# A change to a kernel

A Trainium2 kernel in raw Bass. Each change is traced through the code before it is run; then its result is given, and at the end why.

## The inputs

From the reference program:

~~~python
D_MODEL = 1024
BATCH = 1
SEQ = 512
DEPTH = 1
RET_HEADS = 4
RET_QK_DIM = 128
RET_V_DIM = 256
RET_CHUNK = 128
RET_QK_WIDTH = RET_HEADS * RET_QK_DIM
RET_V_WIDTH = RET_HEADS * RET_V_DIM
ROPE_BASE = 10000.0
SGU_GROUPS = 4
SGU_GROUP_DIM = 256
SGU_CHUNK = 128
SGU_WIDTH = SGU_GROUPS * SGU_GROUP_DIM
IN_WIDTHS = (RET_QK_WIDTH, RET_QK_WIDTH, RET_V_WIDTH, RET_V_WIDTH, SGU_WIDTH, SGU_WIDTH, D_MODEL, D_MODEL)
IN_WIDTH = 7168
IN_SPLITS = (512, 1024, 2048, 3072, 4096, 5120, 6144)
PEER_HEADS = 8
PEER_N_KEYS = 128
PEER_N_EXPERTS = PEER_N_KEYS * PEER_N_KEYS
PEER_KEY_DIM = 256
PEER_HALF = PEER_KEY_DIM // 2
PEER_TOPK = 16
PEER_TOKEN_BLOCK = 128
N_MOD = 6
EPS = 1e-6
_first_inputs = first_inputs
_narrow_inputs = first_inputs
CHUNK = 64
GDN_HEADS = 4
GDN_DK = 128
GDN_DV = 128
CONV_W = 4
GLA_HEADS = 4
GLA_DK = 64
GLA_DV = 128
GLA_RANK = 16
GLA_NORMALIZER = 16.0
HGRN_HEADS = 4
HGRN_EXPAND = 128
HGRN_DV = 128
LB_FLOOR = 1e-30
N_EXPERTS = 16
N_GROUPS = 4
def setup_inputs(seed=0):
    out = dict(first_inputs(seed))
    for name, value in second_inputs(seed + 1).items():
        if name != "x":
            out[name + "_2"] = value
    for name, value in third_inputs(seed + 2).items():
        if name != "x":
            out[name + "_3"] = value
    return out
def setup_inputs(seed=0):
    import zlib
    import numpy as np
    out = dict(_drawn_inputs(seed))
    spreads = {}
    factors = {}
    for name, (base, spread) in spreads.items():
        noise = np.random.default_rng([zlib.crc32(name.encode()), seed]).standard_normal(out[name].shape)
        drawn = base * np.exp(spread * noise) if base else spread * noise
        out[name] = __import__('jax').numpy.asarray(drawn.astype(out[name].dtype))
    for name, factor in factors.items():
        out[name] = (out[name] * factor).astype(out[name].dtype)
    return out
~~~

## The kernel

This version passes the check below. Parts that the changes do not touch are left out, as marked.

~~~python
from collections import namedtuple
from contextlib import ExitStack, contextmanager
from itertools import count
import numpy as np
import concourse.bass as bass
from concourse import mybir
F32 = mybir.dt.float32
U32 = mybir.dt.uint32
F32R = mybir.dt.float32r
ACT = mybir.ActivationFunctionType
ALU = mybir.AluOpType
AX = mybir.AxisListType
P = 128
SEQ = 512
NT = SEQ // P
D = 1024
KD = D // P
BANK = 512
# ... lines 19 to 22 left out
PIECE = KD // 2 * BANK
SLOTS = 4
# ... lines 25 to 28 left out
def stage(nc, name, *signals):
    sems = [nc.alloc_semaphore(f"{name}_{s}") for s in signals]
    clear_retired(nc)
    with nc.Block(no_gpsimd_drain=True) as block:
        yield (block, *sems)
    RETIRED.extend(sems)
# ... lines 35 to 39 left out
def buffers(nc, **shapes):
    with ExitStack() as ctx:
        made = []
        for name, shape in shapes.items():
            shape, dtype = (shape, F32) if isinstance(shape, list) else shape
            made.append(place(nc, ctx, f"{name}_{next(NUMBERS)}", shape, dtype))
        yield made
# ... lines 47 to 54 left out
    half = cut.shape[1] // 2
# ... lines 56 to 58 left out
        c, half = divmod(core.loaded, 2)
# ... lines 60 to 66 left out
def weights(core, half, p, k, n):
    return [piece(part, half, p, k, n) for part in (core.high, core.low)]
def take(core, name, number):
    first = core.taken
# ... lines 71 to 73 left out
def plan_splits(core, end):
    start, core.splits = core.splits, min(end, 2 * len(core.plan))
    return start
def split(nc, dve, whole, high, low):
# ... lines 78 to 80 left out
def split_piece(nc, core, dve, c, half, cols=PIECE):
    if isinstance(c, int):
        if c >= len(core.plan):
            return
        cols = core.plan[c][1][half].shape[1] * core.plan[c][1][half].shape[2]
    dve.wait_ge(core.landed[half], 16 * (c + 1))
    if not isinstance(c, int) or c > 0:
        if half == 0:
            dve.wait_ge(core.used, c)
        else:
            dve.wait_ge(core.products, QUARTERS * c)
    split(nc, dve, core.raw[:, half, 0:cols], core.high[:, half, 0:cols], core.low[:, half, 0:cols]).then_inc(core.split[half], 1)
def cast_piece(nc, core, act, c, half):
    cols = core.plan[c][1][half].shape[1] * core.plan[c][1][half].shape[2]
    act.wait_ge(core.landed[half], 16 * (c + 1))
    if half == 0:
        act.wait_ge(core.used, c)
    else:
        act.wait_ge(core.products, QUARTERS * c)
    return nc.scalar.copy(core.high[:, half, 0:cols], core.raw[:, half, 0:cols])
def low_piece(nc, core, dve, c, half, cast, number):
    cols = core.plan[c][1][half].shape[1] * core.plan[c][1][half].shape[2]
    dve.wait_ge(cast, number)
    nc.vector.tensor_tensor(core.low[:, half, 0:cols], core.raw[:, half, 0:cols], core.high[:, half, 0:cols].bitcast(F32), ALU.subtract).then_inc(core.split[half], 1)
# ... lines 105 to 107 left out
def product(nc, out, a, b, start, stop):
    nc.tensor.matmul(out, a[0], b[0], start=start, stop=False)
    nc.tensor.matmul(out, a[0], b[1], start=False, stop=False)
    return nc.tensor.matmul(out, a[1], b[0], start=False, stop=stop)
def two_parts(buf):
    return buf[:, 0], buf[:, 1]
def halves(parts, *index):
    return [part[(slice(None),) + index] for part in parts]
# ... lines 116 to 118 left out
        with eng.Fori(0, loops) as i:
            for u in range(2):
                yield 2 * i + u, (first + u) // 2 + i, (first + u) % 2, first + u + 2 * i
    for j in range(2 * loops, number):
        c = first + j
        yield j, c // 2, c % 2, c
# ... lines 125 to 131 stand in the diff
    idle = lambda turn, odd: turn - (base + (base % 2 != odd)) // 2 + 1
    bank = lambda odd, t: core.ps[:, 4 * odd + t, :]
    aside_signals, aside_pool, aside_dve, aside_act, aside_pe = aside if aside is not None else ((), None, None, None, None)
    lines_first = aside is not None and aside_pe is None and aside_act is None
    after_signals, after_pe, after_act = after if after is not None else ((), None, None)
    with stage(nc, name, "free0", "free1", "convolved", "loaded", "first_run", "var_ready", "root_ready", *aside_signals, *after_signals) as (
# ... lines 138 to 144 left out
        if beside is not None:
            @block.gpsimd
            def _(pool):
                beside[0](pool, var_ready, root_ready)
        @block.sync
        def _(sp):
            for dst, src in loads:
                sp.dma_start(dst, src).then_inc(loaded, 16)
            load_ahead(core, sp, core.splits + 2)
        @block.tensor
        def _(pe):
            if aside_pe is not None:
# ... lines 157 to 162 stand in the diff
                        p, k2, width = core.plan[first][1][half].shape
                        w = weights(core, half, p, k2, width)
                        rows = isinstance(layout, list)
                        count = len(layout) if rows else NT
                        for t in range(count):
                            for k in range(k2):
                                kk = half * k2 + k
                                x = halves(xT, kk, slice(None))
# ... lines 171 to 178 left out
                            if half == 1:
                                mm.then_inc(core.products, QUARTERS - t if t == count - 1 else 1)
                        if half == 0:
                            mm.then_inc(core.used, 1)
            if after_pe is not None:
                pe.wait_ge(free[base % 2], 3)
                after_pe(pe, lambda n: bank(base % 2, n), *after_sems)
        @block.vector
        def _(dve):
            dve.sem_inc(free[base % 2], 1)
            if aside_pe is None:
                dve.sem_inc(free[1 - base % 2], 1)
            split_first(nc, core, dve, start, base)
            if loads:
                dve.wait_ge(loaded, 16 * len(loads))
            if beside is not None and len(runs) == 1:
                beside[1](dve, var_ready, root_ready)
            steps = aside_dve(dve, *aside_sems) if aside is not None and aside_pe is None else iter(())
            if aside_pe is not None:
                steps = aside_dve(lambda t: bank(1 - base % 2, t))(dve, *aside_sems)
                advance(steps, 1)
                dve.drain().then_inc(free[1 - base % 2], 1)
            for n, ((_, number, _, how), first) in enumerate(zip(runs, firsts)):
                if beside is not None and n == 1:
                    dve.wait_ge(first_run, 1)
                    beside[1](dve, var_ready, root_ready)
                for j, _, odd, c in pairs(dve, first, number):
                    def convolve_tile(t):
                        dve.wait_ge(core.products, QUARTERS * c + t + 1)
# ... lines 208 to 216 stand in the diff
                        for t in range(NT - 1):
# ... lines 218 to 224 stand in the diff
                        continue
                    for t in range(NT):
                        psum, dest = bank(odd, t), how[-1](t, j)
                        dve.wait_ge(core.products, QUARTERS * c + t + 1)
                        if how[0] == "axpy":
                            done = nc.vector.scalar_tensor_tensor(dest, dest, how[1], psum, ALU.mult, ALU.add)
                        elif how[0] == "mul":
# ... lines 232 to 242 left out
        def _(act):
            convs = 0
            steps = aside_act(act, *aside_sems) if aside_act is not None else iter(())
            for (_, number, layout, how), first in zip(runs, firsts):
# ... lines 247 to 249 left out
                for j, _, odd, c in pairs(act, first, number):
                    count = len(layout) if rows else NT
                    for t in range(count):
                        if how[0] == "conv":
# ... lines 254 to 257 left out
                            if after_act is not None and j == number - 1 and t >= NT - 2:
                                after_act(act, t - NT + 2, lambda n: core.ps[:, 4 * (base % 2) + 2 * n:4 * (base % 2) + 2 * n + 2, :], *after_sems)
                            continue
                        act.wait_ge(core.products, QUARTERS * c + (QUARTERS if t == count - 1 else t + 1))
# ... lines 262 to 285 left out
        self.signals, self.tables, self.loads = signals, tables, loads
# ... lines 287 to 289 left out
        self.steps, self.done = part(eng, *sems) if part is not None else iter(()), 0
    def until(self, number):
        advance(self.steps, number - self.done)
        self.done = max(self.done, number)
# ... lines 294 to 296 left out
def turning(nc, core, y, yT, pair):
    bank = lambda n: core.ps[:, pair[n // 2 % 2] + n % 2, :]
    view = lambda n: bank(n).rearrange("p (f t) -> p f t", f=4)
    mine = lambda t: (2 * t, 2 * t + 1)
    def turn(pe, t, turned, cleared):
        if t >= 2:
            pe.wait_ge(cleared, 2 * t - 2)
        for n in mine(t):
            for q in range(4):
                f = 4 * (n % 2) + q
                mm = nc.tensor.transpose(bank(n)[:, q * P:(q + 1) * P], y[:, t, f * P:(f + 1) * P], core.ident[:])
            mm.then_inc(turned, 1)
    def copy(act, t, turned, copied):
        for n in mine(t):
            act.wait_ge(turned, n + 1)
            nc.scalar.copy(yT[0][transposed_bank(KD, n)], view(n)).then_inc(copied, 1)
# ... lines 313 to 319 left out
def project_along(nc, core, name, xT, runs, banks, side, kt=KD):
    firsts = [take(core, r[0], r[1]) for r in runs]
    chunks = [(first + j, j, run) for run, first in zip(runs, firsts) for j in range(run[1])]
    base = firsts[0]
    start = plan_splits(core, 2 * core.taken + 1)
    bank = lambda n: core.ps[:, banks[n % len(banks)], :]
    paired = PAIRED if len(banks) > 1 else [(t, half) for t in range(NT) for half in range(2)]
    stashing = any(run[3][0] == "stash" for run in runs)
    with stage(nc, name, "freed", *[f"stashed{n}" for n in range(NT if stashing else 0)], "evacuated", "cast", "loaded", *side.signals) as (block, freed, *sems):
        stashed, evacuated, cast, sems = sems[0:NT if stashing else 0], sems[NT if stashing else 0], sems[(NT if stashing else 0) + 1], sems[(NT if stashing else 0) + 2:]
# ... lines 330 to 414 left out
        done = nc.vector.scalar_tensor_tensor(out[:, back:], u[:, 0:SEQ - back], tap(width - 1 - back), out[:, back:], ALU.mult, ALU.add)
    return done
def columns(buf):
    return lambda t, j: buf[:, t, bass.ds(j * BANK, BANK)]
# ... lines 419 to 423 left out
def transpose_tile(nc, core, t, nf, src, transposed):
    groups = nf // 4
    for half in range(groups):
        bank = (groups * t + half) % 8
        for q in range(4):
            f = 4 * half + q
            mm = nc.tensor.transpose(core.ps[:, bank, q * P:(q + 1) * P], src[:, t, f * P:(f + 1) * P], core.ident[:])
        mm.then_inc(transposed, 1)
def transposed_bank(nf, n):
    t, half = divmod(n, nf // 4)
    return (slice(None), slice(4 * half, 4 * half + 4), slice(t * P, (t + 1) * P))
def transposed_view(core, n):
    return core.ps[:, n % 8, :].rearrange("p (f t) -> p f t", f=4)
def copy_transposed(nc, core, act, nf, dst, transposed, copied=None):
    for n in range(NT * nf // 4):
        act.wait_ge(transposed, n + 1)
        done = nc.scalar.copy(dst[transposed_bank(nf, n)], transposed_view(core, n))
        if copied is not None:
            done.then_inc(copied, 1)
def rest_of_transposed(nc, core, dve, nf, parts, copied):
    for n in range(NT * nf // 4):
        at = transposed_bank(nf, n)
        dve.wait_ge(copied, n + 1)
        nc.vector.tensor_tensor(parts[1][at], transposed_view(core, n), parts[0][at].bitcast(F32), ALU.subtract)
def transpose(nc, core, name, src, dst, nf=KD):
    with stage(nc, name, "transposed", "copied") as (block, transposed, copied):
        @block.tensor
        def _(pe):
            for t in range(NT):
                transpose_tile(nc, core, t, nf, src, transposed)
        @block.scalar
        def _(act):
            copy_transposed(nc, core, act, nf, dst[0], transposed, copied)
        @block.vector
        def _(dve):
            rest_of_transposed(nc, core, dve, nf, dst, copied)
def row_stats(nc, core, dve, src, mv, width, groups, first=0):
# ... lines 461 to 474 left out
def inverse_root(nc, core, pool, v, eps, ready, done, number=0):
# ... lines 476 to 479 left out
def norm(nc, core, name, src, dst, dstT, eps, rms, gain, shift, rows=()):
    with stage(nc, name, "rows_loaded", "var_ready", "root_ready", "scaled_ready", "centred", "gained", "normed", "transposed", "copied") as (
            block, rows_loaded, var_ready, root_ready, scaled_ready, centred, gained, normed, transposed, copied):
        mv = core.mv[:, 0:NT, :]
# ... lines 484 to 538 left out
def closing(nc, core, name, src, yT, how, x, h, eps, rms, gain, shift, loads=(), rows=()):
    first = take(core, name, 2)
    start = plan_splits(core, 2 * core.taken + 1)
    bank = lambda t, j: core.ps[:, 4 * j + t, :]
    view = lambda b: core.ps[:, b, :].rearrange("p (f t) -> p f t", f=4)
    turned_bank = lambda t, half: 4 + 2 * (t % 2) + half
    normed_bank = lambda t, half: 2 * t + half
    part = lambda t, j: x[:, t, j * BANK:(j + 1) * BANK]
    mv = core.mv[:, 0:NT, :]
    with stage(nc, name, "loaded", "rows_loaded", "turned", "raised", "lowered", "summed", "var_ready", "root_ready", "cast", "normed", "transposed", "copied") as (
# ... lines 549 to 558 left out
            def turn(t):
                if t >= 2:
                    pe.wait_ge(lowered, 2 * t - 2)
                for half in range(2):
                    for q in range(4):
                        f = 4 * half + q
                        mm = nc.tensor.transpose(core.ps[:, turned_bank(t, half), q * P:(q + 1) * P], src[:, t, f * P:(f + 1) * P], core.ident[:])
                    mm.then_inc(turned, 1)
# ... lines 567 to 631 left out
        def _(dve):
# ... lines 633 to 678 left out
            if loads:
                dve.wait_ge(loaded, 16 * len(loads))
# ... lines 681 to 703 left out
            if first + 2 < len(core.plan):
                low_piece(nc, core, dve, first + 2, 0, cast, 2)
# ... lines 706 to 708 left out
RET_QK_DIM = 128
SGU_GROUPS, SGU_DIM = 4, 256
ADA_LINE = 2 * D
def ada_lines(d, part, k):
    return d["w_ada"][0][k * P:(k + 1) * P, part * ADA_LINE:(part + 1) * ADA_LINE]
def add_lines(nc, dve, rows, line, c):
# ... lines 715 to 730 stand in the diff
            for k in range(KD):
# ... lines 732 to 738 stand in the diff
        def _(pool):
            nc.gpsimd.memset(mod[:, 0:2, :], 0.0).then_inc(zeroed, 1)
            nc.gpsimd.memset(mod[:, 2:6, :], 0.0).then_inc(zeroed, 1)
            for t in range(NT):
                pool.wait_ge(squared, t + 1)
                nc.gpsimd.tensor_scalar(mv[:, t:t + 1, 1:2], mv[:, t:t + 1, 1:2], 1.0 / D, 1e-6, ALU.mult, ALU.add).then_inc(root_ready, 1)
                pool.wait_ge(root_ready, 2 * t + 1)
# ... lines 746 to 822 stand in the diff
    signals = ("ada_used", "ada_landed0", "ada_landed1")
    def pool_part(pool, used, *landed):
        for n, (part, k) in enumerate(lines):
            if n >= 2:
                pool.wait_ge(used, n - 1)
            pool.dma_start(ring[:, n % 2, :], ada_lines(d, part, k)).then_inc(landed[n % 2], 16)
    def dve_part(dve, used, *landed):
        for n, (part, k) in enumerate(lines):
            dve.wait_ge(landed[n % 2], 16 * (n // 2 + 1))
            rows = mod[:, 2 * part:2 * part + 2, :].rearrange("p a f -> p (a f)")
            add_lines(nc, dve, rows, ring[:, n % 2, :], c_col[:, k:k + 1]).then_inc(used, 1)
            yield
    return signals, pool_part, dve_part, None, None
# ... lines 836 to 838 left out
def retention(nc, core, d, mod, qk, v, rot, qkT, y, cosine, sine):
    H = RET_HEADS
    ra, rb, weights = core.row_b[:, 0:512], core.row_b[:, 512:1024], core.tmp
    decay = rot[:, :, 0:SEQ]
    rows = mod[:, 2:6, :].rearrange("p a f -> p (a f)")
    turned_bank = lambda n: core.ps[:, 4 + n % 2, :]
    loads = [(cosine[:], d["const_cos"]), (sine[:], d["const_sin"])]
# ... lines 846 to 849 left out
    def pe_part(pe, loaded, rotated, transposed, moved, spread, cleared, decay_loaded, scored, weighted, summed, copied):
        def spread_rows(n):
            for q in (2 * n, 2 * n + 1):
                if q >= 4:
                    pe.wait_ge(cleared, q - 3)
                nc.tensor.matmul(core.ps[:, q % 4, :], core.ones[:], rows[:, q * BANK:(q + 1) * BANK], start=True, stop=True).then_inc(spread, 1)
        def turn(t):
            pe.wait_ge(rotated, t + 1)
            if t:
                pe.wait_ge(moved, 2 * t)
            for n in (2 * t, 2 * t + 1):
                for q in range(4):
                    f = 4 * (n % 2) + q
                    mm = nc.tensor.transpose(turned_bank(n)[:, q * P:(q + 1) * P], rot[:, t, f * P:(f + 1) * P], core.ident[:])
                mm.then_inc(transposed, 1)
        def score(h):
            if h == 0:
                pe.wait_ge(cleared, 8)
                pe.wait_ge(moved, 2 * NT)
# ... lines 869 to 937 left out
    def act_part(act, loaded, rotated, transposed, moved, spread, cleared, decay_loaded, scored, weighted, summed, copied):
# ... lines 939 to 942 left out
        def move(t):
            for n in (2 * t, 2 * t + 1):
                act.wait_ge(transposed, n + 1)
                nc.scalar.copy(qkT[transposed_bank(KD, n)], turned_bank(n).rearrange("p (f t) -> p f t", f=4)).then_inc(moved, 1)
# ... lines 947 to 970 left out
def retention_features(nc, core, d, mod, y, gate, yT):
    n = NT * RET_HEADS
    mv = core.mv[:, 0:n, :]
    turn, copy, rest = turning(nc, core, y, yT, (4, 6))
    loads = [(core.row_a[:], d["ret_gn_g"][0, :].partition_broadcast(P)), (core.row_b[:], d["norm2_g"][0, :].partition_broadcast(P))]
    part = lambda g: y[:, g // RET_HEADS, (g % RET_HEADS) * RET_DV:(g % RET_HEADS + 1) * RET_DV]
# ... lines 977 to 1014 left out
def spatial(nc, core, d, u, gates, yT, mixer, mixer_b):
    mv = core.mv[:, 0:NT, :]
    sv = lambda t: gates[:, t, :]
    mixed_at = lambda t, g: core.ps[:, 4 + 2 * (t % 2) + g // 2, (g % 2) * SGU_DIM:(g % 2 + 1) * SGU_DIM]
    turn, copy, rest = turning(nc, core, u, yT, (6, 4))
    loads = [(core.row_a[:], d["sgu_ln_g"][0, :].partition_broadcast(P)), (core.row_b[:], d["sgu_ln_b"][0, :].partition_broadcast(P)),
# ... lines 1021 to 1046 left out
    def dve_part(dve, loaded, masked, mixer_loaded, var_ready, root_ready, normed, mixed, gated, turned, copied, cleared):
# ... lines 1048 to 1057 left out
        dve.wait_ge(loaded, 16 * len(loads))
# ... lines 1059 to 1071 left out
            rest(dve, t, copied, cleared)
            yield
    return Side(("masked", "mixer_loaded", "var_ready", "root_ready", "normed", "mixed", "gated", "turned", "copied", "cleared"), SPATIAL_ORDER,
                pe_part, act_part, dve_part, pool_part, loads)
def first_mixer(nc, core, d, mod, c_col):
    with buffers(nc, a=[P, NT, D], b=[P, NT, D], c=[P, NT, D]) as (a, b, c):
# ... lines 1078 to 1085 stand in the diff
        project_along(nc, core, "in_gate_a", core.hT, [("gate_a", 2, "token", ("act", ACT.Sigmoid, columns(c)))], (0, 1, 2, 3),
                      retention_features(nc, core, d, mod, a, core.x, yT))
        project(nc, core, "ret_out", yT, [("ret_out", 2, "token", ("mul", columns(c), columns(a)))])
        project(nc, core, "in_usv", core.hT, [("u", 2, "token", ("act", ACT.Gelu, columns(c))),
                                              ("sv", 2, "token", ("act", ACT.Gelu, columns(b)))])
        with buffers(nc, mixer=[P, SGU_GROUPS, P], mixer_b=[P, SGU_GROUPS]) as (mixer, mixer_b):
            project_along(nc, core, "in_gate_b", core.hT, [("gate_b", 2, "token", ("act", ACT.Sigmoid, columns(core.x)))], (0, 1, 2, 3),
                          spatial(nc, core, d, c, b, yT, mixer, mixer_b))
        project(nc, core, "sgu_out", yT, [("sgu_out", 2, "token", ("mad", columns(core.x), columns(a)))])
# ... lines 1095 to 1129 left out
def root_of_squares(nc, core, pool, v, squared, done, number):
    pool.wait_ge(squared, number + 1)
# ... lines 1132 to 1138 left out
def leave(nc, core, first_g, gain, shift):
    t, h = NT - 1, core.h
    mv = core.mv[:, t, :]
    x_rows, h_rows = [buf[:, t, :].rearrange("p (a b) -> p a b", a=KD) for buf in (core.x, h)]
    plan_splits(core, 2 * core.taken + 1)
    with stage(nc, "leave", "squared", "var_ready", "root_ready", "normed", "transposed", "copied", "cast", "lowered") as (
# ... lines 1145 to 1154 left out
        def _(pe):
            def warm(bank):
                for _ in range(WARMING):
                    nc.tensor.matmul(core.ps[:, bank, :], core.ones[:], core.x[:, 0, 0:BANK], start=True, stop=True)
# ... lines 1159 to 1173 left out
        def _(dve):
            def lower(n):
                at = transposed_bank(KD, n)
                dve.wait_ge(copied, n + 1)
                return nc.vector.tensor_tensor(core.hT[1][at], transposed_view(core, n), core.hT[0][at].bitcast(F32), ALU.subtract)
# ... lines 1179 to 1194 left out
def peer(nc, core, d, mod):
    H, K, Q = UNIT_HEADS, TOPK, UNIT_PICKS
    rows = d["peer_uv"]
    gate2, product_tmp = mod[:, 5, :], mod[:, 4, :]
    first = take(core, "peer_q", UNITS)
# ... lines 1200 to 1207 left out
    with buffers(nc, qT=[P, PAIRS, SEQ], keysT=[P, PAIRS, PEER_KEYS], scores_even=[P, PAIRS, PEER_KEYS],
# ... lines 1209 to 1212 left out
        with stage(nc, "peer", "keys_loaded", "queried", "kept", "turned", "cast", "steps_ready", "evacuated", "projected", "key_scored", "copied", "read", "shifted",
# ... lines 1214 to 1227 left out
            sums = room[:, 512:1024].rearrange("p (h n) -> p h n", h=H)
# ... lines 1229 to 1232 left out
            first_g, gain, shift = qT[:, 0:KD, 0:P], qT[:, KD:2 * KD, 0:P], qT[:, 0:KD, P:2 * P]
# ... lines 1234 to 1533 left out
            def _(act):
                def copy_scores(m, bank):
# ... lines 1536 to 1539 left out
                    nc.scalar.copy(key_scores(t)[:, UNIT_PAIRS * j:UNIT_PAIRS * (j + 1), :],
                                   core.ps[:, bank, :].rearrange("p (g n) -> p g n", g=UNIT_PAIRS)).then_inc(copied, 1)
                def raise_scores(m):
# ... lines 1543 to 1545 left out
                    nc.scalar.activation(top, top, ACT.Exp).then_inc(raised, 1)
# ... lines 1547 to 1551 left out
                nc.scalar.copy(query, core.ps[:, 4, :]).then_inc(kept, 1)
                act.wait_ge(turned, 1)
                nc.scalar.copy(qT[:, 0:4, 0:P], core.ps[:, 5, :].rearrange("p (f t) -> p f t", f=4)).then_inc(kept, 1)
                copy_scores(0, 6)
                cast_piece(nc, core, act, first + 1, 0).then_inc(cast, 1)
                for j in range(UNITS):
                    if j >= 2:
                        copy_scores(j - 1, 6 + (j - 1) % 2)
                    for f in range(4):
                        act.wait_ge(core.products, QUARTERS * (first + j) + f + 1)
                        lo = 0 if j else P
                        nc.scalar.copy(qT[:, 4 * j + f, lo:SEQ], core.ps[:, f, 0:SEQ - lo]).then_inc(evacuated, 1)
# ... lines 1564 to 1574 left out
                    if j < UNITS - 1:
                        cast_piece(nc, core, act, first + j + 1, 1).then_inc(cast, 1)
                    if j == 0:
                        raise_scores(0)
                    if j < UNITS - 2:
                        cast_piece(nc, core, act, first + j + 2, 0).then_inc(cast, 1)
# ... lines 1581 to 1585 left out
                    activate(n)
                    if n % Q == Q // 2 + 4 and n // Q + LEAD < NT * UNITS:
                        raise_scores(n // Q + LEAD)
                    if i == 2 and 1 <= t < NT - 1:
                        for j in range(UNITS):
                            copy_scores(UNITS * (t + 1) + j, j)
# ... lines 1592 to 1598 stand in the diff
    w_in = d["w_in"][0]
    plan = []
    add = lambda name, w, lo, n: plan.extend((name, kmajor(w, lo + i * BANK, BANK)) for i in range(n))
    add("qk", w_in, 0, 2)
    add("v", w_in, 1024, 2)
    add("g_ret", w_in, 2048, 2)
# ... lines 1605 to 1637 left out
def load_rows(nc, name, loads, zeroed=()):
    with stage(nc, name, "loaded") as (block, loaded):
        @block.sync
        def _(sp):
            for dst, src in loads:
                sp.dma_start(dst, src).then_inc(loaded, 16)
            sp.wait_ge(loaded, 16 * len(loads))
# ... lines 1645 to 1663 left out
def gated_heads(nc, core, y, gate, gain, width, before=None):
# ... lines 1665 to 1667 left out
    mv = core.mv[:, 0:n, :]
# ... lines 1669 to 1675 left out
        part = lambda g: y[:, g // heads, (g % heads) * width:(g % heads + 1) * width]
# ... lines 1677 to 1700 left out
LEVELS = 7
SMALL, SMALL_LEVELS = 32, 5
# ... lines 1703 to 1706 left out
def delta_scan(nc, core, d, qkvT, beta_row, g_row, g_tmp, dt_bias, a_rate, cols, masks, small_mask, u, vb, o, keys, attn, edge, diag, rhs):
# ... lines 1708 to 1713 left out
    part, prod = (core.tmp[:, q:q + 2, :].rearrange("p q (n t) -> p (q n) t", t=P) for q in (0, 2))
# ... lines 1715 to 1717 left out
    bank = lambda kind, g: core.ps[:, 2 * kind + g, :].rearrange("p (n t) -> p n t", n=NT)
# ... lines 1719 to 1753 left out
        for half in range(2):
# ... lines 1755 to 1839 left out
        for part, spread in enumerate((on.units_spread0, on.units_spread1)):
# ... lines 1841 to 1874 left out
        for half in range(2):
# ... lines 1876 to 1950 left out
        for half in range(2):
# ... lines 1952 to 2044 left out
    with buffers(nc, qkvT=[P, 3 * H, SEQ], beta_row=[H, SEQ], g_row=[H, SEQ], g_tmp=[H, SEQ], dt_bias=[H, 1], a_rate=[H, 1],
                 cols=[P, 3, H, NT], masks=[P, LEVELS, P], small_mask=[P, SMALL_LEVELS, SMALL]) as (
            qkvT, beta_row, g_row, g_tmp, dt_bias, a_rate, cols, masks, small_mask):
        u, vb = core.x[:, :, 0:H * P], core.x[:, :, H * P:2 * H * P]
        with buffers(nc, taps=[P, 4, 3 * H]) as (taps,):
# ... lines 2050 to 2054 left out
        with buffers(nc, keys=[P, 2, PACKED], attn=[P, 2, PACKED], edge=[P, NT, P], diag=[P, 8, P], rhs=[P, 2, P]) as (
                keys, attn, edge, diag, rhs):
# ... lines 2057 to 2060 left out
LAST = LEVELS
# ... lines 2062 to 2066 left out
def channel_decay(nc, core, name, units, v, o, masks, runs, tables, sums=None):
# ... lines 2068 to 2076 left out
    steps = [(u, level) for u in range(len(units)) for level in (LAST, *range(LEVELS))]
# ... lines 2078 to 2081 left out
    with buffers(nc, keys=[P, AHEAD, SEQ], queries=[P, AHEAD, HALF], scores=[P, 2, H, SEQ], q_tile=[P, SEQ], far=[P, FAR, P],
                 bias=[P, FAR], cross=[P, H, FAR, P]) as (keys, queries, scores, q_tile, far, bias, cross):
# ... lines 2084 to 2431 left out
def branch_features(nc, core, o, gate, gain, share, oT, squash_share, tables, loads, ahead, bound=None):
    heads = GDN_HEADS
    mv = core.mv[:, 0:NT * heads, :]
    bank = lambda t: core.ps[:, 4 + t, :]
# ... lines 2436 to 2475 left out
        part = lambda g: o[:, g // heads, (g % heads) * P:(g % heads + 1) * P]
# ... lines 2477 to 2502 left out
    with buffers(nc, o=[P, NT, SEQ], gain=[P, P], lr=[16, SEQ]) as (o, gain, lr):
        def close(name, gain_name, gate_name, runs, out_plan, squash_share, ahead=(), bound=None, decay=None):
# ... lines 2505 to 2516 left out
        with buffers(nc, masks=[P, LEVELS, P], qkT=[P, 4, SEQ], v=[P, NT, SEQ], w2=[16, 256], b2=[P, 2], logs=[P, 2, SEQ], last=[P, 2, NT]) as (
                masks, qkT, v, w2, b2, logs, last):
# ... lines 2519 to 2522 left out
        with buffers(nc, masks=[P, LEVELS, P], q=[P, 4, SEQ], logs=[P, 4, SEQ], v=[P, NT, SEQ], k=[P, 4, SEQ], last=[P, 4, NT], lb=[P, 7, 4]) as (
                masks, q, logs, v, k, last, lb):
# ... lines 2525 to 2530 left out
    with buffers(nc, yT=([P, 2, KD, SEQ], F32R)) as (yT,):
# ... lines 2532 to 2535 left out
    first = take(core, "router", 1)
    start = plan_splits(core, 2 * core.taken)
    n = NT * GROUPS
    with buffers(nc, score_row=[EXPERTS, SEQ], score=[P, NT, EXPERTS], sel=[P, NT, EXPERTS], bias=[P, EXPERTS], pair_sums=[P, n, 6], best=[P, n], beats=[P, n, 4, 4],
                 same=[P, n, 4, 4], rank=[P, n, 4], g_rank=[P, n], total=[P, NT], before=[P, 4, 4]) as (
            score_row, score, sel, bias, pair_sums, best, beats, same, rank, g_rank, total, before):
# ... lines 2542 to 2613 left out
    with buffers(nc, before=[P, P], resets=[P, NT, EXPERTS], order=[P, NT, EXPERTS], number=[P, EXPERTS], whole=([P, EXPERTS], U32),
                 tiles=[P, EXPERTS], base=[P, EXPERTS], place_f=[P, NT, EXPERTS], mine=[P, NT, EXPERTS], part=[P, NT, EXPERTS],
                 row_f=[P, NT, 2], slot_steps=[P, ROW_TILES], piece_steps=[P, PIECES], reached=[P, ROW_TILES, EXPERTS],
                 owner=[P, ROW_TILES]) as (
            before, resets, order, number, whole, tiles, base, place_f, mine, part, row_f, slot_steps, piece_steps, reached, owner), \
# ... lines 2619 to 2688 left out
    taken = []
# ... lines 2690 to 2692 left out
    turn = {piece: n for n, piece in enumerate(taken)}
    with buffers(nc, combine=[P, NT, EXPERTS], chosen=[P, NT, EXPERTS], rows_of=([P, NT, 2], U32), share_of=[P, NT, 2],
                 pieces_of=([P, ROW_TILES, PIECES], U32)) as (combine, chosen, rows_of, share_of, pieces_of):
# ... lines 2696 to 2698 left out
        with buffers(nc, raw=[P, RAW_PIECES, PIECE], last_cut=([P, 2, PIECE], F32R), hidden=[P, 2, FF], silu_g=[P, FF], hidden_high=([P, 2, 2, P], F32R),
                     hidden_low=([P, 2, 2, P], F32R), rows_out=[P, 2, D]) as (raw, last_cut, hidden, silu_g, hidden_high, hidden_low, rows_out), \
# ... lines 2701 to 2898 left out
                def lower(t):
                    for n in (2 * t, 2 * t + 1):
                        at = transposed_bank(KD, n)
                        dve.wait_ge(copied, n + 1)
                        nc.vector.tensor_tensor(core.hT[1][at], transposed_view(core, n), core.hT[0][at].bitcast(F32), ALU.subtract)
# ... lines 2904 to 3207 left out
def mamba_branch(nc, core, d, y, xbc, gate, rates):
    H, tiles = S_HEADS, 2 * KD
    dt_row, cs_row, dt_bias, a_rate, cols = rates
    with buffers(nc, skip=[P, H]) as (skip,):
        with buffers(nc, taps=[P, 4, tiles], conv_bias=[P, tiles]) as (taps, conv_bias):
# ... lines 3213 to 3224 left out
            project(nc, core, "mamba_in", core.hT, [("xbc", 4, "feature", ("conv", taps, conv_bias, 4, feature_tiles(xbc)))],
                    loads=[(taps[:], d["s_conv_c_3"]), (conv_bias[:], d["s_conv_b_c_3"]), (skip[:], d["s_d_3"][0, :].partition_broadcast(P))],
                    after=(("squashed", "turned", "taken"), turn_values, copy_values))
# ... lines 3228 to 3260 left out
def conv_ffn(nc, core, d, out):
# ... lines 3262 to 3271 left out
    gain, shift = core.row_a[:], core.row_b[:]
    mv = core.mv[:, 0:NT, :]
    with buffers(nc, taps=[P, 2, 3, FF_TILES], conv_bias=[P, 2, FF_TILES], hidden=[P, FF_TILES, SEQ], gate=[P, 2, 2, SEQ], low=([P, 8, SEQ], F32R)) as (
            taps, conv_bias, hidden, gate, low):
        high = over(nc, core.h, "hidden_high", [P, 8, SEQ], F32R)
# ... lines 3277 to 3460 left out
def build(nc, d, out):
    core = Core()
    core.plan, core.loaded, core.taken, core.splits = plan_one(d) + plan_two(d) + plan_three(d), 0, 0, 0
    with ExitStack() as ctx:
# ... lines 3465 to 3486 left out
        with stage(nc, "start", "zeroed") as (block, zeroed):
            @block.gpsimd
            def _(pool):
                nc.gpsimd.memset(core.minus_half[:], -0.5)
                nc.gpsimd.memset(core.ones[:], 1.0)
                nc.gpsimd.memset(core.ident[:], 0.0).then_inc(zeroed, 1)
                pool.wait_ge(zeroed, 1)
                nc.gpsimd.affine_select(out=core.ident[:], in_=core.ident[:], compare_op=ALU.not_equal, fill=1.0,
                                        base=0, pattern=[[-1, P]], channel_multiplier=1)
# ... lines 3496 to 3506 left out
        core.kept_h = nc.dram_tensor("kept_h", (P, NT, D), F32, kind="Internal").ap()
# ... lines 3508 to 3530 left out
def column_tiles(v):
    return np.ascontiguousarray(v.reshape(-1, P).T)
# ... lines 3533 to 3535 left out
        out[:, FEW_AT * n:FEW_AT * n + part.shape[1]] = part
    return out
def laid_out(inputs):
    a = {k: np.ascontiguousarray(v) for k, v in inputs.items()}
    a["sgu_w_t"] = np.ascontiguousarray(np.transpose(a.pop("sgu_w")[0], (2, 0, 1)))
    a["sgu_b_t"] = np.ascontiguousarray(a.pop("sgu_b")[0].T)
# ... lines 3542 to 3547 stand in the diff
    a["gdn_a_log_c_2"] = a.pop("gdn_a_log_2").reshape(-1, 1)
    a["gla_b2_c_2"] = column_tiles(a.pop("gla_b2_2")[0])
    a["hgrn_lb_c_2"] = column_tiles(a.pop("hgrn_lb_logits_2")[0])
    into = np.concatenate([a.pop("w_gate_2")[0], a.pop("w_up_2")[0]], -1).reshape(EXPERTS, KD, P, 2 * FF)
    back = a.pop("w_down_2")[0].reshape(EXPERTS, 2, P, D)
# ... lines 3553 to 3581 left out
~~~

## The check

Each version is built for the chip and then run in the instruction-level simulator with its race detector on. The run must end, and the outputs must be finite and agree with the reference within bounds. A version can fail by a data race, a semaphore race, a deadlock, NaN or inf, wrong values, a read of memory that it has not written, or a refusal by the build. The simulator fills memory that was never written with NaN and refuses most reads of bytes that still belong to an earlier tile. The race detector takes semaphore waits and drains, with what follows from them, as order. Queue order serves between TensorE's matmuls and transposes, except in the row-tile case below; on another engine it does not order a compute instruction's write after an earlier compute instruction's read, whatever the distance. It also counts as data races, when nothing orders them, two engines on one PSUM bank and 32-partition quadrant, reads included; two matmuls from different row tiles of one tiling mode into one bank and quadrant; and two Pool instructions in which different Q7 cores both read or both write the same 16 partitions, the cores being counted from each operand's start partition. A wait on an engine's compute instruction covers its earlier compute instructions. Most reads of SBUF or PSUM bytes last written under another tensor's name are refused, padding included.

## Change 1, to the kernel above

~~~diff
--- before.py
+++ after.py
@@ -125,7 +125,7 @@
 def advance(steps, number):
     for _ in range(number):
         next(steps, None)
-def project(nc, core, name, xT, runs, kt=KD, loads=(), beside=None, aside=None, after=None, deferred=False):
+def project(nc, core, name, xT, runs, kt=KD, loads=(), beside=None, aside=None, after=None, deferred=False, begun=False):
     firsts = [take(core, r[0], r[1]) for r in runs]
     base = firsts[0]
     start = plan_splits(core, 2 * core.taken + (0 if deferred else 1))
@@ -157,6 +157,8 @@
                 aside_pe(pe, lambda t: bank(1 - base % 2, t), *aside_sems)
             for (_, number, layout, _), first in zip(runs, firsts):
                 for _, turn, odd, c in pairs(pe, first, number):
+                    if begun and first == base:
+                        continue
                     pe.wait_ge(free[odd], idle(turn, odd))
                     for half in range(2):
                         pe.wait_ge(core.split[half], c + 1)
@@ -208,9 +210,12 @@
                         convolve(nc, dve, bank(odd, t), how[1], how[2], how[3], 4 * j + t, how[-1](t, j)).then_inc(convolved, 1)
                         if t == NT - 1:
                             dve.drain().then_inc(free[odd], 1)
-                    if lines_first:
+                    under_way = begun and first == base
+                    if lines_first and not under_way:
                         advance(steps, 2)
-                    if not deferred or c + 1 < core.taken:
+                    if under_way and start > 2 * c + 2:
+                        pass
+                    elif not deferred or c + 1 < core.taken:
                         split_piece(nc, core, dve, c + 1, 0)
                     advance(steps, 2 if not lines_first else 0)
                     if how[0] == "conv":
@@ -218,7 +223,7 @@
                             convolve_tile(t)
                     if not isinstance(c, int) or c + 1 < core.taken:
                         split_piece(nc, core, dve, c + 1, 1)
-                    advance(steps, 2)
+                    advance(steps, 4 if lines_first and under_way else 2)
                     if how[0] == "conv":
                         convolve_tile(NT - 1)
                     if how[0] in ("act", "conv"):
@@ -715,16 +720,23 @@
     dve.drain()
     return nc.vector.scalar_tensor_tensor(rows, line, c, rows, ALU.mult, ALU.add)
 WARMING = 4
-def first_rows(nc, core, d, mod, c_col, gain):
+def first_rows(nc, core, d, mod, c_col):
     ring = over(nc, core.hT_whole, "ada_ring", [P, SLOTS, ADA_LINE])
     rows = mod[:, 0:2, :].rearrange("p a f -> p (a f)")
     mv = core.mv[:, 0:NT, :]
     h = core.h
-    plan_splits(core, 1)
-    with stage(nc, "entry", "zeroed", "c_loaded", "bias_loaded", "gain_loaded", "silu_done", "used", "multiplied", "summed", "shift_ready",
-               "rest_loaded", "squared", "root_ready", "centred", "normed", "transposed", "copied", *[f"landed{n}" for n in range(SLOTS)], *[f"x_loaded{t}" for t in range(NT)]) as (
-                block, zeroed, c_loaded, bias_loaded, gain_loaded, silu_done, used, multiplied, summed, shift_ready,
-                rest_loaded, squared, root_ready, centred, normed, transposed, copied, *loads):
+    first = core.taken
+    bank = lambda t: core.ps[:, 4 * (first % 2) + t, :]
+    turned_bank = lambda t, half: core.ps[:, 4 * (1 - first % 2) + 2 * (t % 2) + half, :]
+    warm_bank = bank(3)
+    sums = turned_bank(0, 0)[:, 0:2 * KD].rearrange("p (a k) -> p a k", a=2)
+    plan_splits(core, 2 * first + 3)
+    with buffers(nc, zT=[P, KD, SEQ], cols=[P, 2, KD], gain=[P, KD]) as (zT, cols, gain), \
+            stage(nc, "entry", "zeroed", "c_loaded", "bias_loaded", "gain_loaded", "silu_done", "used_line", "multiplied", "summed", "rest_loaded",
+                  "squared", "root_ready", "centred", "turned", "moved", "modulated", "raised", "cast", "lowered",
+                  *[f"landed{n}" for n in range(SLOTS)], *[f"x_loaded{t}" for t in range(NT)]) as (
+                block, zeroed, c_loaded, bias_loaded, gain_loaded, silu_done, used_line, multiplied, summed, rest_loaded,
+                squared, root_ready, centred, turned, moved, modulated, raised, cast, lowered, *loads):
         landed, x_loaded = loads[0:SLOTS], loads[SLOTS:]
         @block.sync
         def _(sp):
@@ -732,7 +744,7 @@
                 if 2 <= k < NT + 2:
                     sp.dma_start(core.x[:, k - 2, :], d["x"][0, (k - 2) * P:(k - 1) * P, :]).then_inc(x_loaded[k - 2], 16)
                 if k >= SLOTS:
-                    sp.wait_ge(used, k - SLOTS + 1)
+                    sp.wait_ge(used_line, k - SLOTS + 1)
                 sp.dma_start(ring[:, k % SLOTS, :], ada_lines(d, 0, k)).then_inc(landed[k % SLOTS], 16)
             load_ahead(core, sp, core.splits + 2)
         @block.gpsimd
@@ -746,77 +758,142 @@
                 nc.gpsimd.tensor_tensor(mv[:, t:t + 1, 1:2], mv[:, t:t + 1, 1:2], core.minus_half[:, 0:1, :], ALU.pow).then_inc(root_ready, 1)
         @block.scalar
         def _(act):
+            def centre(t):
+                act.wait_ge(root_ready, 2 * t + 2)
+                nc.scalar.activation(h[:, t, :], core.x[:, t, :], ACT.Copy, scale=mv[:, t, 1:2]).then_inc(centred, 1)
+            def move(t):
+                for half in range(2):
+                    act.wait_ge(turned, 2 * t + half + 1)
+                    nc.scalar.copy(zT[transposed_bank(KD, 2 * t + half)], turned_bank(t, half).rearrange("p (f t) -> p f t", f=4)).then_inc(moved, 1)
+            def round_tile(k):
+                act.wait_ge(modulated, k + 1)
+                nc.scalar.copy(core.hT[0][:, k, :], zT[:, k, :]).then_inc(raised, 1)
             act.dma_start(c_col[:], d["c_col"]).then_inc(c_loaded, 16)
             act.wait_ge(zeroed, 1)
             act.dma_start(rows[0:1, :], d["b_ada"][:, 0:ADA_LINE]).then_inc(bias_loaded, 16)
-            act.dma_start(gain, d["norm1_g"][0, :].partition_broadcast(P)).then_inc(gain_loaded, 16)
+            act.dma_start(gain[:], d["norm1_g_c"]).then_inc(gain_loaded, 16)
             act.wait_ge(c_loaded, 16)
             nc.scalar.activation(c_col[:], c_col[:], ACT.Silu).then_inc(silu_done, 1)
             act.wait_ge(zeroed, 2)
             act.dma_start(mod[0:1, 2:6, :].rearrange("p a f -> p (a f)"), d["b_ada"][:, ADA_LINE:]).then_inc(rest_loaded, 16)
-            for t in range(NT):
-                act.wait_ge(root_ready, 2 * t + 2)
-                nc.scalar.activation(h[:, t, :], core.x[:, t, :], ACT.Copy, scale=mv[:, t, 1:2]).then_inc(centred, 1)
-            for q in range(2):
-                act.wait_ge(summed, q + 3)
-                nc.scalar.copy(mod[:, 0, q * BANK:(q + 1) * BANK], core.ps[:, q, :]).then_inc(shift_ready, 1)
-            copy_transposed(nc, core, act, KD, core.hT[0], transposed, copied)
+            centre(0)
+            centre(1)
+            move(0)
+            centre(2)
+            move(1)
+            centre(3)
+            move(2)
+            move(3)
+            for k in range(KD // 2):
+                round_tile(k)
+            act.wait_ge(core.landed[1], 16 * (first + 1))
+            nc.scalar.copy(core.high[:, 1, :], core.raw[:, 1, :]).then_inc(cast, 1)
+            for k in range(KD // 2, KD):
+                round_tile(k)
+            cast_piece(nc, core, act, first + 1, 0).then_inc(cast, 1)
             act.wait_ge(rest_loaded, 16)
         @block.tensor
         def _(pe):
-            for t in range(NT):
+            def warm(t):
                 pe.wait_ge(x_loaded[t], 16)
                 for _ in range(WARMING):
-                    nc.tensor.matmul(core.ps[:, 7, :], core.ones[:], core.x[:, t, 0:BANK], start=True, stop=True)
-            for n, q in enumerate((2, 3, 0, 1)):
-                pe.wait_ge(multiplied, n // 2 + 1)
-                nc.tensor.matmul(core.ps[:, q, :], core.ones[:], rows[:, q * BANK:(q + 1) * BANK], start=True, stop=True).then_inc(summed, 1)
-            for t in range(NT):
-                pe.wait_ge(normed, t + 1)
-                transpose_tile(nc, core, t, KD, h, transposed)
+                    nc.tensor.matmul(warm_bank, core.ones[:], core.x[:, t, 0:BANK], start=True, stop=True)
+            def turn(t):
+                pe.wait_ge(centred, t + 1)
+                if t >= 2:
+                    pe.wait_ge(moved, 2 * t - 2)
+                for half in range(2):
+                    for q in range(4):
+                        f = 4 * half + q
+                        mm = nc.tensor.transpose(turned_bank(t, half)[:, q * P:(q + 1) * P], h[:, t, f * P:(f + 1) * P], core.ident[:])
+                    mm.then_inc(turned, 1)
+            def sum_columns(part):
+                pe.wait_ge(multiplied, part + 1)
+                if part == 0:
+                    pe.wait_ge(moved, 2 * NT - 2)
+                for k in range(4 * part, 4 * part + 4):
+                    for which in range(2):
+                        mm = nc.tensor.matmul(sums[:, which, k:k + 1], rows[:, which * D + k * P:which * D + (k + 1) * P], core.ones[:, 0:1], start=True, stop=True)
+                mm.then_inc(summed, 1)
+            warm(0)
+            warm(1)
+            turn(0)
+            warm(2)
+            turn(1)
+            warm(3)
+            turn(2)
+            turn(3)
+            sum_columns(0)
+            sum_columns(1)
+            for k in range(KD):
+                half = k // (KD // 2)
+                pe.wait_ge(core.split[half], first + 1)
+                pe.wait_ge(lowered, k + 1)
+                w = weights(core, half, P, KD // 2, BANK)
+                for t in range(NT):
+                    mm = product(nc, bank(t), halves(core.hT, k, slice(t * P, (t + 1) * P)), [v[:, k % (KD // 2), :] for v in w], k == 0, k == KD - 1)
+                    if k == KD - 1:
+                        mm.then_inc(core.products, 1)
+                if k == KD // 2 - 1:
+                    mm.then_inc(core.used, 1)
         @block.vector
         def _(dve):
             def line(k):
                 dve.wait_ge(landed[k % SLOTS], 16 * (k // SLOTS + 1))
-                add_lines(nc, dve, rows, ring[:, k % SLOTS, :], c_col[:, k:k + 1]).then_inc(used, 1)
+                add_lines(nc, dve, rows, ring[:, k % SLOTS, :], c_col[:, k:k + 1]).then_inc(used_line, 1)
+            def last_line(part):
+                for which in range(2):
+                    at = slice(which * D + part * BANK, which * D + (part + 1) * BANK)
+                    done = add_lines(nc, dve, rows[:, at], ring[:, (KD - 1) % SLOTS, at], c_col[:, KD - 1:KD])
+                done.then_inc(multiplied, 1)
             def measure(t):
                 dve.wait_ge(x_loaded[t], 16)
                 nc.vector.tensor_tensor_reduce(out=h[:, t, :], in0=core.x[:, t, :], in1=core.x[:, t, :], scale=1.0, scalar=0.0, op0=ALU.mult,
                                                op1=ALU.add, accum_out=mv[:, t, 1:2]).then_inc(squared, 1)
-            def lower(t):
-                for n in (2 * t, 2 * t + 1):
-                    at = transposed_bank(KD, n)
-                    dve.wait_ge(copied, n + 1)
-                    nc.vector.tensor_tensor(core.hT[1][at], transposed_view(core, n), core.hT[0][at].bitcast(F32), ALU.subtract)
+            def take_columns(part):
+                mine = slice(4 * part, 4 * part + 4)
+                dve.wait_ge(summed, part + 1)
+                nc.vector.scalar_tensor_tensor(cols[:, 1, mine], sums[:, 1, mine], 1.0, gain[:, mine], ALU.add, ALU.mult)
+                nc.vector.tensor_copy(cols[:, 0, mine], sums[:, 0, mine])
+                dve.drain()
+            def modulate(k):
+                if k == 0:
+                    dve.wait_ge(moved, 2 * NT)
+                nc.vector.tensor_scalar(zT[:, k, :], zT[:, k, :], cols[:, 1, k:k + 1], cols[:, 0, k:k + 1], ALU.mult, ALU.add).then_inc(modulated, 1)
+            def lower(k):
+                dve.wait_ge(raised, k + 1)
+                nc.vector.tensor_tensor(core.hT[1][:, k, :], zT[:, k, :], core.hT[0][:, k, :].bitcast(F32), ALU.subtract).then_inc(lowered, 1)
             dve.wait_ge(silu_done, 1)
             dve.wait_ge(bias_loaded, 16)
             for k in range(KD - 1):
                 line(k)
                 if 2 <= k < NT + 2:
                     measure(k - 2)
-            k = KD - 1
-            dve.wait_ge(landed[k % SLOTS], 16 * (k // SLOTS + 1))
-            for q in (1, 0):
-                at = slice(q * D, (q + 1) * D)
-                add_lines(nc, dve, rows[:, at], ring[:, k % SLOTS, at], c_col[:, k:k + 1]).then_inc(multiplied, 1)
-            split_piece(nc, core, dve, 0, 0)
+            dve.wait_ge(landed[(KD - 1) % SLOTS], 16 * ((KD - 1) // SLOTS + 1))
+            last_line(0)
+            last_line(1)
+            split_piece(nc, core, dve, first, 0)
             dve.wait_ge(gain_loaded, 16)
-            for q in range(2):
-                dve.wait_ge(summed, q + 1)
-                at = slice(q * BANK, (q + 1) * BANK)
-                nc.vector.scalar_tensor_tensor(mod[:, 1, at], core.ps[:, 2 + q, :], 1.0, gain[:, at], ALU.add, ALU.mult)
-            dve.drain()
-            dve.wait_ge(shift_ready, 2)
-            for t in range(NT):
-                dve.wait_ge(centred, t + 1)
-                nc.vector.tensor_tensor(h[:, t, :], h[:, t, :], mod[:, 1, :], ALU.mult)
-                dve.drain()
-                nc.vector.tensor_tensor(h[:, t, :], h[:, t, :], mod[:, 0, :], ALU.add).then_inc(normed, 1)
-                if t == 2:
-                    lower(0)
+            take_columns(0)
+            modulate(0)
+            modulate(1)
+            lower(0)
+            modulate(2)
             lower(1)
+            modulate(3)
             lower(2)
+            take_columns(1)
+            modulate(4)
             lower(3)
+            modulate(5)
+            low_piece(nc, core, dve, first, 1, cast, 1)
+            lower(4)
+            modulate(6)
+            lower(5)
+            modulate(7)
+            lower(6)
+            lower(7)
+            low_piece(nc, core, dve, first + 1, 0, cast, 2)
 def other_rows(nc, core, d, mod, c_col):
     ring = over(nc, core.h, "ada_ring", [P, 2, ADA_LINE])
     lines = [(part, k) for k in range(KD) for part in (1, 2)]
@@ -1078,8 +1155,9 @@
         features = lambda buf: buf[:].rearrange("p t (q n) -> p (t q) n", n=SEQ)
         token_major = d["x"].rearrange("b (t p) f -> p (b t) f", p=P)
         yT = over(nc, core.h, "yT_high", [P, KD, SEQ], F32R), over(nc, b, "yT_low", [P, KD, SEQ], F32R)
-        project(nc, core, "in_qkv", core.hT, [("qk", 2, "token", ("act", ACT.Copy, columns(a))),
-                                              ("v", 2, "token", ("act", ACT.Copy, columns(b)))], aside=other_rows(nc, core, d, mod, c_col))
+        project(nc, core, "in_qkv", core.hT, [("qk", 1, "token", ("act", ACT.Copy, columns(a))),
+                                              ("qk", 1, "token", ("act", ACT.Copy, lambda t, j: columns(a)(t, 1))),
+                                              ("v", 2, "token", ("act", ACT.Copy, columns(b)))], aside=other_rows(nc, core, d, mod, c_col), begun=True)
         with buffers(nc, cosine=[P, NT, 64], sine=[P, NT, 64]) as (cosine, sine):
             project_along(nc, core, "retain", core.hT, [("g_ret", 2, "token", ("act", ACT.Silu, columns(core.x)))], (6, 7),
                           retention(nc, core, d, mod, a, b, core.h, features(c), a, cosine, sine))
@@ -1592,7 +1670,7 @@
         leave(nc, core, first_g, gain, shift)
 def block_one(nc, core, d):
     with buffers(nc, mod=[P, 6, D], c_col=[P, KD]) as (mod, c_col):
-        first_rows(nc, core, d, mod, c_col, core.row_a[:])
+        first_rows(nc, core, d, mod, c_col)
         first_mixer(nc, core, d, mod, c_col)
         peer(nc, core, d, mod)
 def plan_one(d):
@@ -3542,6 +3620,7 @@
     a["peer_uv"] = np.concatenate([a.pop("peer_u")[0], a.pop("peer_v")[0]], 1)
     a["sub_keys_t"] = np.ascontiguousarray(
         np.transpose(a.pop("peer_sub_keys")[0].reshape(PAIRS, PEER_KEYS, P), (2, 0, 1)))
+    a["norm1_g_c"] = column_tiles(a.pop("norm1_g")[0])
     a["c_col"] = column_tiles(a.pop("c")[0])
     a["gdn_conv_c_2"] = np.stack([column_tiles(tap) for tap in a.pop("gdn_conv_2")[0]], 1)
     a["gdn_dt_bias_c_2"] = a.pop("gdn_dt_bias_2").reshape(-1, 1)
~~~

### Trace

1. The hunks, in order.
 - `project` gains `begun`. With it, the PE loop skips the chunks of the run whose `first == base`. The DVE loop changes its line counts and skips `split_piece(c + 1, 0)` if `start > 2 * c + 2`.
 - `first_rows` is rewritten. It normalises x, transposes it into `zT`, sums the ada rows to columns `cols`, modulates feature-major, splits into `core.hT`, and runs the products of chunk `first` itself. New buffers are `zT`, `cols` and `gain`. It uses PSUM banks 0-3 (product, warm) and 4-7 (turned, sums).
 - `in_qkv` splits "qk" into two runs of one and passes `begun=True`.
 - `block_one` drops the gain argument, and `laid_out` adds `norm1_g_c`.

2. Counters. `first = core.taken` = 0, and `take` is not called in `first_rows`. `plan_splits(core, 2 * first + 3)` sets splits to 3, covering pieces 0/0, 0/1 and 1/0. `load_ahead(core, sp, core.splits + 2)` loads up to 5 pieces. In `project`, takes are qk (1), qk (1), v (2), so firsts = 0, 1, 2 and `core.taken` = 4. `start` = 3 and splits becomes 9. `split_first(nc, core, dve, start, base)` is left out; its call presumably handles pieces from start up to the first chunk's two. With start 3 nothing of chunk 0 remains. Its body is not printed.

3. Does the load of piece 4 (chunk 2, half 0) wait on something not yet produced? `load_ahead` is left out; raw has one slot per half, so loading chunk 1 half 0 needs split of chunk 0 half 0, and piece 4 needs split[0] to reach 2. Both are produced inside the entry stage: `split_piece(first, 0)` and `low_piece(first + 1, 0, cast, 2)`. Piece 3 needs split[1] at 1, produced by `low_piece(first, 1, cast, 1)`. All occur.

4. Overlap of raw and high. `cast_piece(first + 1, 0)` waits landed[0] ≥ 32 and `core.used` ≥ 1. `used` is incremented by the last product at k = 3. That needs `lowered` ≥ 4 and split[0] ≥ 1. The ACT order is: round 0-3, cast of half 1, round 4-7, cast_piece. PE k = 0..3 needs lower(0..3), all before DVE waits cast 1. No cycle. The low write of chunk 1 half 0 on DVE follows cast 2, which follows `used`. The first cast, `core.high[:, 1, :]`, has no earlier reader. It uses all PIECE columns, and piece 0/1 is 4×512 = 2048 = PIECE, so it closes.

5. DVE and ACT chain. DVE: take_columns(0) waits summed 1; modulate(0) waits moved 8; lower(0) waits raised 1; take_columns(1) waits summed 2. PE `sum_columns(0)` waits multiplied 1 and moved 6; `sum_columns(1)` waits multiplied 2. ACT move needs turned, centred from root_ready, from squared. measure(k - 2) runs at k = 2..5. No cycle. PE warm(t) before turn(t - 1) waits only loads.

6. PSUM banks. turned_bank(t, half) = 4 + 2(t%2) + half: t = 0 gives 4, 5, t = 1 gives 6, 7, t = 2 gives 4, 5. turn(2) waits moved 2, so tile 0 is copied. turn(3) waits moved 4. `sums` sits in bank 4, last held by t = 2, whose copies are moved 5 and 6; the wait for 6 closes that. ACT then reads banks 6 and 7 only.
 Is bank 4 free when `sum_columns(1)` writes while DVE reads part 0? PE issues `sum_columns(1)` after `multiplied` ≥ 2. DVE does last_line(0), last_line(1), split_piece, then take_columns(0), which waits summed 1 and reads `sums[:, 1, 0:4]` from bank 4. PE's `sum_columns(1)` matmuls write `sums[:, which, 4:8]` in the same bank 4, all four quadrants (M = 128).

7. Does anything order those? PE waits multiplied 2 for part 1; DVE signalled it before take_columns(0). DVE take_columns(0) waits only `summed` ≥ 1, which the last matmul of part 0 raises. No later wait on PE stands between `sum_columns(0)` and `sum_columns(1)` on a DVE read, and DVE does not wait summed 2 until take_columns(1). So the part 1 matmuls and the part 0 reads by `scalar_tensor_tensor` and `tensor_copy` are unordered. The Trainium skill's PSUM page states that two engines on one bank and quadrant collide even at disjoint columns, and the check counts this as a data race.
 Could the time gap hide it? The split_piece and gain wait lie between multiplied 2 and the read, so in practice part 1 may finish earlier; but the check takes semaphore waits and drains as order, not time. No such wait exists: split_piece waits `core.landed[0]`, a DMA, and gain is a DMA.
 Could `modulate` order it? It comes after. The `moved` wait concerns ACT. The pair stays open.

8. Same-engine reads. `last_line` drains inside `add_lines`. Its rows were written by `line(6)`; `add_lines` drains before its final instruction. `take_columns` ends in a drain before `modulate` reads `cols`. `modulate(k)` reads zT written by ACT, after moved 8. `lower(k)` reads zT after `raised`, which follows `modulated`.

9. hT against the ring. The ring lies over `core.hT_whole`, read by last_line on DVE. ACT writes hT[0] in round_tile(0) after `modulated`, which DVE raises after last_line. DVE's own lower writes come after the `raised` wait, covering its earlier reads. hT is written before products read it, in the tensor's own name.

10. Warm bank is 3 = bank(3). Product t = 3 overwrites it with start=True on the same queue, which orders these TensorE writes. `transpose` start behaviour is unchanged. `c_col` as [P, 1] scalar and `ones[:, 0:1]` as a moving operand are legal; `rows` and `ones` are float32 as before. `zT`, 16 KiB per partition, is released at the stage's end; the sum of SBUF cannot be formed from the printed lines.

11. `project` with begun. For chunk 0, DVE: `lines_first` is true and under_way true. At c = 0, `start > 2` holds with 3, so split 1/0 is skipped; split 1/1 waits products QUARTERS × 1. Chunk 0 raises products four times, one per t; QUARTERS is left out, but the passing tail gives `QUARTERS - t if t == count - 1`, t = 3, which equals 1 only if QUARTERS is 4. The constant NT suggests 4. ACT evacuates bank(0, t). PE starts at chunk 1 on odd = 1; idle(1's turn 0, odd 1) = 1, met by the initial `sem_inc`. Chunk 1's j is 0 with column lambda 1. Ada lines: 4 per chunk over 4 chunks = 16, matching 2×8.

12. Forecast. The unordered pair in step 7 exists on every schedule, since the detector goes by order rather than time: PE's part 1 column sums in bank 4 against DVE's part 0 reads of bank 4. No cycle was found, and values look consistent. A data race is the likely first failure.

Verdict before the run: it fails with a data race (chance of passing: 12 in 100).

### Result

The version failed with a data race.

~~~text
PsumBankConflict: PSUM bank conflict (core 0): DVE READ(psum) and the earlier PE WRITE(psum) both use PSUM bank 4, partitions 0-31, and nothing orders them: the earlier instruction is PE instruction #64 and engine DVE is only synchronized with PE instructions through #56.
Prior Instruction I-258 :  PE Matmult out=[dt.float32@psum_set+2063:[[4096, 128], [1, 1]]] in=[dt.float32@ones_set:[[128, 128], [1, 1]], dt.float32@mod_0_set+1920:[[6144, 128], [1, 128]]] start_tensor_calc=True stop_tensor_calc=True tile_size=(128, 128) tile_position=(0, 0)  update:S[entry_summed]++1
Current Instruction I-419 : DVE TensorScalarPtr wait:S[entry_summed]>=1 out=[dt.float32@cols_4_set+8:[[16, 128], [1, 4]]] in=[dt.float32@psum_set+2056:[[4096, 128], [1, 4]], 1, dt.float32@gain_5_set:[[8, 128], [1, 4]]] op0=AluOpType.add reverse0=False op1=AluOpType.mult reverse1=False apply_transpose=False is_tensor_scalar_addr=False is_scalar_tensor_tensor=True is_tensor_tensor_scan=False negate_second_output=False 
~~~

## Trying a fix

Step 7 found it. PE's write at psum 2063 is `which` = 1, `k` = 7, the last of part 1 (#64); DVE's read at 2056 waits `summed` 1, hence #56. Both are in bank 4. Part 0's reads must wait for both parts, already free to finish.

~~~diff
--- before.py
+++ after.py
@@ -853,5 +853,5 @@
             def take_columns(part):
                 mine = slice(4 * part, 4 * part + 4)
-                dve.wait_ge(summed, part + 1)
+                dve.wait_ge(summed, 2)
                 nc.vector.scalar_tensor_tensor(cols[:, 1, mine], sums[:, 1, mine], 1.0, gain[:, mine], ALU.add, ALU.mult)
                 nc.vector.tensor_copy(cols[:, 0, mine], sums[:, 0, mine])
~~~

With `summed` at 2 every column sum has left PE before DVE first reads bank 4, and the later products write banks 0 to 3. No cycle arises: `sum_columns(1)` needs only `multiplied` 2 and the moves, none of which waits on `take_columns`. What remains is anything the early stop hid: the left-out `split_first` with `start` 3, and the lines of `project` with `begun`. These look consistent, so a pass is likely. Chance of passing: 82 in 100.

The patched version passed the check.

The pass confirms that the wait for `summed` 2 orders both parts' sums before the bank 4 reads. It shows nothing of a chip, where the patched version was not run. The patch cures the fault and gives up only the overlap of `take_columns(0)` with `sum_columns(1)`. "Must wait for both parts" is too strong: part 1 placed in bank 5, emptied by `moved` 6, would also separate them. No other printed place needs the same mend.

## Why change 1 failed

The rule, stated in the check and on the Trainium skill's PSUM page, goes by bank and 32-partition quadrant, so disjoint columns of one bank do not help. Before the change each of the four row sums had a bank of its own, `core.ps[:, q, :]`, and each read waited for the sum in its bank.

A chip would be harmed when the two overlap: the skill says the hardware does not arbitrate, raises `PSUM_COLLISION` and can return wrong reads. How often they would overlap is not run; the `split_piece` in between may hide it.

The trace in hindsight. Step 7 decided it, and step 6 supplied the bank and M = 128. Steps 2 and 3 rested on the unprinted bodies of `split_first` and `load_ahead`, and step 11 inferred QUARTERS as 4. The space sum in step 10 could not be formed. The patched version keeps all those lines and alters only the count that `take_columns` waits for, so its pass settles these doubts for the build and the simulator.

To carry over. When a change sums in parts into PSUM and another engine reads one part while TensorE may write the next, check that the parts lie in different banks or different 32-partition quadrants, or that waits or drains order the read and the write; disjoint columns of one bank and quadrant do not suffice.
